# A change to a kernel

A Trainium2 kernel in raw Bass. Each change is traced through the code before it is run; then its result is given, and at the end why.

## The inputs

From the reference program:

~~~python
D_MODEL = 1024
BATCH = 1
SEQ = 512
DEPTH = 2
N_MEM = 256
D_MIX = D_MODEL
D_DIFF = D_MIX // 2
N_DIFF_HEADS = 4
DIFF_V_DIM = D_DIFF // N_DIFF_HEADS
DIFF_QK_DIM = DIFF_V_DIM // 2
ROPE_DIM = DIFF_QK_DIM // 4
ROPE_THETA = 500000.0
D_GMLP = D_MIX - D_DIFF
N_GMLP_GROUPS = 4
GMLP_GROUP_DIM = D_GMLP // N_GMLP_GROUPS
CHUNK = 128
Q_BLOCK = 128
N_CROSS_HEADS = 4
CROSS_HEAD_DIM = D_MODEL // N_CROSS_HEADS
D_FF = ((8 * D_MODEL // 3 + 255) // 256) * 256
D_IN = 3 * D_DIFF + 2 * D_GMLP
NORM_EPS = 1e-6
NEG_INF = -1e30
kernel_name = 'hybrid_diffattn_gmlp_macaron'
_drawn_inputs = setup_inputs
def setup_inputs(seed: int = 0) -> dict:
    key = jax.random.key(seed)
    ks = jax.random.split(key, 32)
    f32 = jnp.float32
    def nrm(k, shape, fan_in):
        return jax.random.normal(k, shape, f32) * (fan_in ** -0.5)
    def gain(k, shape):
        return 1.0 + 0.02 * jax.random.normal(k, shape, f32)
    L = DEPTH
    return {
        'x': jax.random.normal(ks[0], (BATCH, SEQ, D_MODEL), f32),
        'mem': jax.random.normal(ks[1], (BATCH, N_MEM, D_MODEL), f32),
        'positions': jnp.broadcast_to(jnp.arange(SEQ, dtype=jnp.int32)[None, :], (BATCH, SEQ)),
        'ffn1_norm': gain(ks[2], (L, D_MODEL)),
        'ffn1_wgu': nrm(ks[3], (L, D_MODEL, 2 * D_FF), D_MODEL),
        'ffn1_wd': nrm(ks[4], (L, D_FF, D_MODEL), D_FF),
        'mix_norm': gain(ks[5], (L, D_MODEL)),
        'w_in': nrm(ks[6], (L, D_MODEL, D_IN), D_MODEL),
        'lam_q1': 0.1 * jax.random.normal(ks[7], (L, DIFF_QK_DIM), f32),
        'lam_k1': 0.1 * jax.random.normal(ks[8], (L, DIFF_QK_DIM), f32),
        'lam_q2': 0.1 * jax.random.normal(ks[9], (L, DIFF_QK_DIM), f32),
        'lam_k2': 0.1 * jax.random.normal(ks[10], (L, DIFF_QK_DIM), f32),
        'subln': gain(ks[11], (L, DIFF_V_DIM)),
        'gmlp_ln_g': gain(ks[12], (L, N_GMLP_GROUPS, GMLP_GROUP_DIM)),
        'gmlp_ln_b': 0.02 * jax.random.normal(ks[13], (L, N_GMLP_GROUPS, GMLP_GROUP_DIM), f32),
        'gmlp_ws': nrm(ks[14], (L, N_GMLP_GROUPS, CHUNK, CHUNK), CHUNK),
        'gmlp_bs': gain(ks[15], (L, N_GMLP_GROUPS, CHUNK)),
        'w_out': nrm(ks[16], (L, D_MIX, D_MODEL), D_MIX),
        'cross_norm': gain(ks[17], (L, D_MODEL)),
        'mem_norm': gain(ks[18], (L, D_MODEL)),
        'cross_wq': nrm(ks[19], (L, D_MODEL, D_MODEL), D_MODEL),
        'cross_wkv': nrm(ks[20], (L, D_MODEL, 2 * D_MODEL), D_MODEL),
        'cross_wo': nrm(ks[21], (L, D_MODEL, D_MODEL), D_MODEL),
        'ffn2_norm': gain(ks[22], (L, D_MODEL)),
        'ffn2_wgu': nrm(ks[23], (L, D_MODEL, 2 * D_FF), D_MODEL),
        'ffn2_wd': nrm(ks[24], (L, D_FF, D_MODEL), D_FF),
        'final_norm': gain(ks[25], (D_MODEL,)),
    }
def setup_inputs(seed=0):
    import zlib
    import numpy as np
    out = dict(_drawn_inputs(seed))
    spreads = {}
    factors = {'ffn1_norm': 4.313,
     'lam_q2': 5.189,
     'subln': 4.606,
     'gmlp_ln_g': 8.0,
     'gmlp_ln_b': 8.0,
     'gmlp_bs': 5.954,
     'cross_norm': 8.0,
     'mem_norm': 8.0,
     'ffn2_norm': 6.488,
     'final_norm': 2.816}
    for name, (base, spread) in spreads.items():
        noise = np.random.default_rng([zlib.crc32(name.encode()), seed]).standard_normal(out[name].shape)
        drawn = base * np.exp(spread * noise) if base else spread * noise
        out[name] = __import__('jax').numpy.asarray(drawn.astype(out[name].dtype))
    for name, factor in factors.items():
        out[name] = (out[name] * factor).astype(out[name].dtype)
    return out
~~~

## The kernel

This version passes the check below. Parts that the changes do not touch are left out, as marked.

~~~python
import math
from contextlib import ExitStack
import numpy as np
import concourse.bass as bass
from concourse import mybir
P = 128
D = 1024
S = 512
M = 256
LAYERS = 2
FF = 2816
KT = D // P
# ... lines 13 to 16 left out
HEADS = 4
# ... lines 18 to 40 left out
FAST = 18
WHOLE = HT - FAST
CHUNKS = 8
FFN_UNITS = 20
def fast_tile(q):
    return WHOLE + q
def chunk_tiles(c):
    return [2 * c, 2 * c + 1] if c < 2 else [3 * c - 2, 3 * c - 1, 3 * c]
# ... lines 49 to 55 stand in the diff
        order += [("S", q), ("DA", c + 1), ("S", q + 1), ("DB", c + 1), ("S", q + 2)]
    return [unit for unit in order if unit[0] != "S" or unit[1] < FAST]
FFN_ORDER = ffn_order()
FFN_AT = {name: n for n, name in enumerate(name for name in FFN_ORDER if name[0] != "S")}
assert len(FFN_AT) == FFN_UNITS == GV - UP1 == UNITS - UP2 and len(FFN_ORDER) == FFN_UNITS + FAST
# ... lines 61 to 74 left out
def macaron_kernel(nc, x, mem, positions, ffn1_norm, ffn1_wgu, ffn1_wd, mix_norm, w_in,
# ... lines 76 to 86 left out
    with ctx:
# ... lines 88 to 133 left out
        raw = sb("raw", [P, 2, 2048])
        w_hi_at = top[0]
        w_hi = sb("w_hi", [P, 2, 2048], f32r)
        top[0] += 256
        w_lo_at = top[0]
        w_lo = sb("w_lo", [P, 2, 2048], f32r)
# ... lines 140 to 156 left out
        wn_hi = sb("wn_hi", [P, 1536], f32r, sh + 32 * K1)
        wn_lo = sb("wn_lo", [P, 1536], f32r, sh + 38 * K1)
        hid_hi = sb("hid_hi", [P, 5, S], f32r, sh + 44 * K1)
        hid_lo = sb("hid_lo", [P, 5, S], f32r, sh + 54 * K1)
# ... lines 161 to 163 left out
        more_hi = sb("more_hi", [P, 2, 1536], f32r, sh + 64 * K1 + 64)
# ... lines 165 to 233 left out
        w_rounded = sem("w_rounded")
        w_split = sem("w_split")
        w_used = sem("w_used")
# ... lines 237 to 253 left out
        rb_ready = sem("rb_ready")
# ... lines 255 to 281 left out
        n_read = sem("n_read")
        n_done = sem("n_done")
        wn_rounded = sem("wn_rounded")
        wn_ready = sem("wn_ready")
        d_done = sem("d_done")
        d_read = sem("d_read")
# ... lines 288 to 353 left out
        def unit_no(L, u, i=0, per=2):
            return L * UNITS + u + per * i
        def used(L, u, i=0, per=2):
            return unit_no(L, u, i, per) + 3
# ... lines 358 to 365 left out
        def whole_no(F, i):
            return F * WHOLE + i + 1
        def fast_no(F, q):
            return F * FAST + q + 1
        def step_no(F, q, n):
            return (F * FAST + q) * 3 + n
        def d_no(F, c, m):
            return (F * CHUNKS + c) * KT + m + 1
# ... lines 374 to 391 stand in the diff
            b = (p % 2) * 256
            return raw[:, u % 2, 0:tiles * 512].rearrange("p (t c) -> p t c", c=512)[:, :, b:b + 256]
        def unit_half(w, half):
# ... lines 395 to 399 left out
        def _(sp):
            def load(L, u, i, per, parts):
                assert len(parts) == 2
                sp.wait_ge(w_split, unit_no(L, u, i, per) + 1)
# ... lines 404 to 407 left out
            def first_load():
                for half in range(2):
                    for g in range(2):
# ... lines 411 to 413 left out
                        sp.dma_start(dst, src.rearrange("(k p) c -> p k c", p=P)).then_inc(first_loaded[half], 16)
            def load_down(L, u, tiles, half, wd):
                sp.wait_ge(w_split, unit_no(L, u) + 1)
                n = len(tiles)
                dst = raw[:, u % 2, 0:n * 512].rearrange("p (t c) -> p t c", c=512)
                for a, b in ((0, n - 1), (n - 1, n)):
                    src = wd[L, (tiles[0] + a) * P:(tiles[0] + b) * P, half * 512:(half + 1) * 512]
                    sp.dma_start(dst[:, a:b, :], src.rearrange("(t p) c -> p t c", p=P)).then_inc(w_loaded[u % 2], 16)
            def ffn_loads(L, up, wgu, wd):
                F = 2 * L + (up == UP2)
# ... lines 424 to 430 stand in the diff
                        for a, c in ((1024, col), (0, col + FF)):
                            sp.dma_start(sraw[i % 2][:, a:a + 1024].rearrange("p (k c) -> p k c", c=P),
                                         wgu[L, :, c:c + P].rearrange("(k p) c -> p k c", p=P)).then_inc(s_loaded[i % 2], 16)
                        continue
                    u = up + FFN_AT[kind, i]
                    if (L, u) == (0, 0):
                        first_load()
                    elif kind == "N":
# ... lines 439 to 453 left out
            for t in range(ST):
                sp.dma_start(x_in[:, t, :], x[0, t * P:(t + 1) * P, :]).then_inc(x_loaded[t], 16)
# ... lines 456 to 467 left out
            for n in range(2):
                for c in range(2):
                    for t in (2 * n, 2 * n + 1):
                        sp.wait_ge(fin_ready if t % 2 == 0 else fin_ready_v, 2 * n + c + 1)
                        sp.dma_start(out[0, t * P:(t + 1) * P, c * 512:(c + 1) * 512], o_sb[:, t, c * 512:(c + 1) * 512])\
                          .then_inc(out_stored, 16)
            sp.wait_ge(out_stored, 16 * ST * 2)
        @block.gpsimd
        def _(pool):
# ... lines 477 to 481 left out
            pool.affine_select(out=ident[:, :], in_=ident[:, :], compare_op=ALU.not_equal, fill=1.0,
                               base=0, pattern=[[-1, P]], channel_multiplier=1).then_inc(setup_pool, 1)
# ... lines 484 to 499 left out
            def stage_sums(L, stage, stats_before):
                if L * 4 + stats_before > 1:
                    pool.wait_ge(stat_done, L * 4 + stats_before - 1)
                if stage in (0, 3):
                    pool.wait_ge(second_forms, fast_no(2 * L + stage // 3, FAST - 1))
# ... lines 505 to 508 left out
            for L in range(0, LAYERS):
# ... lines 510 to 513 left out
                pool.affine_select(out=wsr[:, :, :], in_=wsr[:, :, :], compare_op=ALU.is_ge, fill=0.0,
                                   base=0, pattern=[[0, HEADS], [-1, P]], channel_multiplier=1)\
# ... lines 516 to 537 left out
        def _(act):
# ... lines 539 to 565 left out
            def copy_rb(n, bank):
                act.wait_ge(rb_done, n)
                act.activation(rb[:, :], ps[:, bank, :], ACT.Copy).then_inc(rb_ready, 1)
            def round_masks():
                act.wait_ge(setup_pool, 6)
                act.wait_ge(setup_dve, 1)
                up, down = slice(0, 64), slice(64, P)
# ... lines 573 to 580 left out
            def first_unit(half):
                act.wait_ge(first_loaded[half], 32)
                act.activation(unit_half(w_hi, half), unit_half(raw, half), ACT.Copy)\
                   .then_inc((half_rounded, w_rounded)[half], 1)
# ... lines 585 to 604 left out
            def ffn(L, f, up, stage, rb_no, gain, next_gain, next_unit):
                F = 2 * L + f
                base = unit_no(L, up)
                at_first = (L, f) == (0, 0)
# ... lines 609 to 612 left out
                def pair_scaled(k):
                    if k >= 2:
                        act.wait_ge(t_made, F * 12 + 3 * (k - 1))
                    for b in range(2):
                        last = act.activation(tb[:, k % 2, b, :], h[:, k + 4 * b, :], ACT.Copy,
                                              scale=gains[:, gain + k + 4 * b:gain + k + 4 * b + 1])
                    last.then_inc(t_scaled, 1)
                def pair_rounded(k):
                    act.wait_ge(t_made, F * 12 + 3 * k + 3)
                    act.activation(t_hi[:, k, :, :], t_raw[:, k, :, :], ACT.Copy).then_inc(t_rounded, 1)
                def slot_round(kind, i, slot, size):
                    u = wait_raw(kind, i)
                    act.activation(w_hi[:, slot, 0:size], raw[:, u % 2, 0:size], ACT.Copy).then_inc(w_rounded, 1)
                def whole_silu(i):
                    act.wait_ge(n_gated, whole_no(F, i))
                    act.activation(Gn[:, :], Gn[:, :], ACT.Silu).then_inc(n_silu, 1)
                def whole_hid(i):
                    act.wait_ge(n_read, whole_no(F, i))
                    act.activation(hid_hi[:, hid_slot(i), :], Gn[:, :], ACT.Copy).then_inc(hid_rounded, 1)
                def fast_silu_(q):
                    act.wait_ge(x_read, fast_no(F, q))
# ... lines 634 to 641 stand in the diff
                def first_plain(q):
                    wait_sraw(q)
# ... lines 644 to 650 stand in the diff
                        act.wait_ge(first_product, step_no(F, q - 1, 3))
                    act.wait_ge(form_summed, 3 * (fast_no(F, q) - 1) + 2)
                    act.activation(form_hi[:, 1024:2048], sums[:, 2:4, :].rearrange("p a c -> p (a c)"), ACT.Copy)\
                       .then_inc(first_rounded, 1)
                def second_set(q):
                    if q < 2:
                        act.wait_ge(n_done, F + 1)
                    else:
                        act.wait_ge(second_product, step_no(F, q - 2, 3))
                    act.activation(more_hi[:, q % 2, 1024:1536], sraw[q % 2][:, 512:1024], ACT.Copy).then_inc(second_rounded, 1)
                    act.wait_ge(form_summed, 3 * fast_no(F, q))
                    act.activation(more_hi[:, q % 2, 0:1024], sums[:, 0:2, :].rearrange("p a c -> p (a c)"), ACT.Copy)\
                       .then_inc(second_rounded, 1)
                def copy_y(q):
                    act.wait_ge(first_product, step_no(F, q, 1))
                    if q >= 2:
                        act.wait_ge(hid_ready, hid_no(F, fast_tile(q - 2)))
                    else:
                        act.wait_ge(t_ready, F * 4 + 4)
                    act.activation(G[:, q % 2, 0:HS], ps[:, pair(q) + 1, HS:S], ACT.Copy).then_inc(y_copied, 1)
# ... lines 671 to 678 left out
                def third_round(half):
                    u = wait_raw("N", 3)
                    act.activation(n3_half(n3_hi, half), n3_half(raw[:, u % 2, :], half), ACT.Copy).then_inc(wn_rounded, 1)
# ... lines 682 to 744 stand in the diff
                        copy_c(n - 1)
                    copy_b(n)
                    if r == 0:
                        down_round(c, 1)
                    if r == 2:
                        down_round(c + 1, 0)
                    if n + 1 < FAST:
                        first_sums(n + 1)
                    if n < 2:
                        down_round(1, 2 + n)
                    if r == 0:
                        down_round(c, 2)
                    if r == 1:
                        down_round(c, 3)
                    if n:
                        fast_silu_(n - 1)
                    if n + 1 < FAST:
                        second_set(n + 1)
                final = (L, f) == (LAYERS - 1, 1)
                fast_hid(FAST - 2)
                copy_c(FAST - 1)
# ... lines 766 to 772 stand in the diff
                def round_next(n):
                    u = next_unit + n
                    act.wait_ge(w_loaded[n], 32 * (L * (UNITS // 2) + u // 2 + 1))
                    if n:
                        act.wait_ge(s_split, fast_no(F, FAST - 1))
                    else:
                        act.wait_ge(first_product, step_no(F, FAST - 1, 3))
                    act.activation(w_hi[:, n, :], raw[:, n, :], ACT.Copy).then_inc(w_rounded, 1)
                if not final:
                    round_next(0)
                act.wait_ge(second_forms, fast_no(F, FAST - 1))
# ... lines 784 to 792 left out
            for L in range(0, LAYERS):
# ... lines 794 to 807 left out
                act.wait_ge(w_used, used(L, GV + 1))
# ... lines 809 to 826 left out
                act.wait_ge(w_used, used(L, QQ + 1))
# ... lines 828 to 836 left out
                act.wait_ge(w_used, used(L, KK + 1))
# ... lines 838 to 890 left out
                def exponentials(s):
                    qb, b = s % 4, s % 2
                    N = (qb + 1) * P
# ... lines 894 to 990 left out
        def _(dve):
# ... lines 992 to 1017 left out
            def mean_square(n, bank, col=0):
                dve.wait_ge(stat_done, n - 1)
                dve.tensor_scalar(msq[:, :], ps[:, bank, col:col + ST], 1.0 / D, EPS, ALU.mult, ALU.add)\
                   .then_inc(ms_ready, 1)
# ... lines 1022 to 1096 left out
            def ffn(L, f, up, stage, stat_no, next_gain, next_unit):
                F = 2 * L + f
                base = unit_no(L, up)
                final = (L, f) == (LAYERS - 1, 1)
                def pair_made(k):
                    dve.wait_ge(t_scaled, F * 4 + k + 1)
                    no = F * 12 + 3 * k
                    b = [tb[:, k % 2, a // 2, (a % 2) * HS:(a % 2 + 1) * HS] for a in range(4)]
                    t = [t_raw[:, k, n, :] for n in range(4)]
                    dve.tensor_tensor(out=t[0], in0=b[0], in1=b[1], op=ALU.subtract)
                    dve.tensor_tensor(out=t[2], in0=b[1], in1=b[3], op=ALU.subtract).then_inc(t_made, 1)
                    dve.wait_ge(t_made, no + 1)
                    dve.tensor_tensor(out=t[1], in0=t[2], in1=b[0], op=ALU.subtract).then_inc(t_made, 1)
                    dve.wait_ge(t_made, no + 2)
                    dve.tensor_tensor(out=t[3], in0=t[1], in1=b[2], op=ALU.add).then_inc(t_made, 1)
                def pair_low(k):
                    dve.wait_ge(t_rounded, F * 4 + k + 1)
                    dve.tensor_tensor(out=t_lo[:, k, :, :], in0=t_raw[:, k, :, :], in1=t_hi[:, k, :, :].bitcast(f32),
                                      op=ALU.subtract).then_inc(t_ready, 1)
                def slot_low(n, kind, i, slot, size):
                    u = up + FFN_AT[kind, i]
                    dve.wait_ge(w_rounded, base + n)
                    dve.tensor_tensor(out=w_lo[:, slot, 0:size], in0=raw[:, u % 2, 0:size],
                                      in1=w_hi[:, slot, 0:size].bitcast(f32), op=ALU.subtract).then_inc(w_split, 1)
                def banks(i):
                    return 2 * min(i, 3)
                def whole_gate(i):
                    if i < 3:
                        dve.wait_ge(w_used, base + i + 3)
                    else:
                        dve.wait_ge(n_done, F + 1)
                    if i:
                        dve.wait_ge(hid_ready, hid_no(F, i - 1))
                    dve.tensor_tensor(out=Gn[:, :], in0=ps[:, banks(i), :], in1=rb[:, :], op=ALU.mult).then_inc(n_gated, 1)
                def whole_scale(i):
                    dve.wait_ge(n_silu, whole_no(F, i))
                    dve.tensor_tensor(out=Gn[:, :], in0=Gn[:, :], in1=rb[:, :], op=ALU.mult).then_inc(n_scaled, 1)
                def whole_product(i):
                    dve.wait_ge(n_scaled, whole_no(F, i))
                    dve.tensor_tensor(out=Gn[:, :], in0=ps[:, banks(i) + 1, :], in1=Gn[:, :], op=ALU.mult)\
                       .then_inc(n_read, 1)
# ... lines 1138 to 1142 left out
                def whole_low(i):
                    hid_low(i, Gn[:, :])
# ... lines 1145 to 1154 left out
                def up1(q):
                    dve.wait_ge(first_product, step_no(F, q, 3))
                    dve.wait_ge(c_copied, fast_no(F, q))
                    dve.tensor_tensor(out=U[:, q % 2, HS:S], in0=ps[:, pair(q) + 1, 0:HS], in1=U[:, q % 2, HS:S],
                                      op=ALU.subtract).then_inc(u1_read, 1)
# ... lines 1160 to 1163 left out
                def up0(q):
                    dve.wait_ge(second_product, step_no(F, q, 3))
                    dve.wait_ge(b_copied, fast_no(F, q))
                    dve.tensor_tensor(out=U[:, q % 2, 0:HS], in0=ps[:, pair(q) + 1, 0:HS], in1=U[:, q % 2, 0:HS],
                                      op=ALU.subtract).then_inc(u0_read, 1)
# ... lines 1169 to 1177 left out
                def form_sums(q):
                    dve.wait_ge(s_loaded[q % 2], 32 * (F * (FAST // 2) + q // 2 + 1))
# ... lines 1180 to 1190 left out
                def first_plain(q):
                    dve.wait_ge(first_rounded, 2 * (fast_no(F, q) - 1) + 1)
                    dve.tensor_tensor(out=form_lo[:, 0:1024], in0=sraw[q % 2][:, 1024:2048],
                                      in1=form_hi[:, 0:1024].bitcast(f32), op=ALU.subtract).then_inc(first_forms, 1)
                def first_sums(q):
                    dve.wait_ge(first_rounded, 2 * fast_no(F, q))
                    dve.tensor_tensor(out=form_lo[:, 1024:2048], in0=sums[:, 2:4, :].rearrange("p a c -> p (a c)"),
                                      in1=form_hi[:, 1024:2048].bitcast(f32), op=ALU.subtract).then_inc(first_forms, 1)
                def second_plain(q):
                    dve.wait_ge(second_rounded, 2 * (fast_no(F, q) - 1) + 1)
                    dve.tensor_tensor(out=more_lo[:, q % 2, 1024:1536], in0=sraw[q % 2][:, 512:1024],
                                      in1=more_hi[:, q % 2, 1024:1536].bitcast(f32), op=ALU.subtract).then_inc(s_split, 1)
                def second_sums(q):
                    dve.wait_ge(second_rounded, 2 * fast_no(F, q))
                    dve.tensor_tensor(out=more_lo[:, q % 2, 0:1024], in0=sums[:, 0:2, :].rearrange("p a c -> p (a c)"),
                                      in1=more_hi[:, q % 2, 0:1024].bitcast(f32), op=ALU.subtract).then_inc(second_forms, 1)
                def third_split(half):
                    u = up + FFN_AT["N", 3]
                    dve.wait_ge(wn_rounded, wn_rounded_no(F, 1 + half))
                    dve.tensor_tensor(out=n3_half(n3_lo, half), in0=n3_half(raw[:, u % 2, :], half),
                                      in1=n3_half(n3_hi, half).bitcast(f32), op=ALU.subtract)\
# ... lines 1212 to 1221 stand in the diff
                    if c:
                        dve.wait_ge(d_read, d_read_no(F, c - 1, m))
                    dve.scalar_tensor_tensor(out=h[:, m, :], in0=ps[:, down_bank(c, m), :], scalar=0.5, in1=h[:, m, :],
                                             op0=ALU.mult, op1=ALU.add).then_inc(d_read, 1)
                def add_gap(n, gap):
                    c, ends = gap_ends(n, gap)
                    for m in ends:
                        add_part(c, m)
                def add_last(m):
                    dve.wait_ge(d_done, d_no(F, CHUNKS - 1, m))
                    dve.wait_ge(d_read, d_read_no(F, CHUNKS - 2, m))
# ... lines 1233 to 1294 stand in the diff
                        second_plain(n)
                        if n == 4:
                            down_split(c, 0)
                        if n >= 2:
                            hid_low(fast_tile(n - 2), G[:, n % 2, :])
                        second_sums(n)
                        gate0(n)
                    gate0_scale(n)
                    if n + 1 < FAST:
                        first_plain(n + 1)
# ... lines 1305 to 1311 stand in the diff
                    if r == 2:
                        down_split(c + 1, 0)
                    if n + 1 < FAST:
                        first_sums(n + 1)
                    add_gap(n, 1)
                    if n < 2:
                        down_split(1, 2 + n)
                    if r == 0:
                        down_split(c, 2)
# ... lines 1321 to 1334 left out
                dve.wait_ge(w_rounded, base + FFN_UNITS)
# ... lines 1336 to 1341 left out
                fast_product_(FAST - 1)
                add_gap(FAST, 2)
                down_split(CHUNKS - 1, 1)
                hid_low(fast_tile(FAST - 1), G[:, (FAST - 1) % 2, :])
                def after_add(m):
                    no = tile_no(L, stage, m)
                    if final:
                        dve.wait_ge(h_ready, no)
                        dve.tensor_scalar(scaled[:, m, :], h[:, m, :], gains[:, G_FINAL + m:G_FINAL + m + 1], None, ALU.mult)\
# ... lines 1351 to 1364 stand in the diff
            for L in range(0, LAYERS):
                count = [0]
                def link(ins):
# ... lines 1368 to 1372 left out
                mean_square(L * 4 + 2, 7)
# ... lines 1374 to 1426 left out
                dve.tensor_tensor(out=wsT_lo[:, :, :], in0=ps[:, 5, :].rearrange("p (g c) -> p g c", c=P),
                                  in1=wsT_hi[:, :, :].bitcast(f32), op=ALU.subtract).then_inc(wsT_ready, 1)
# ... lines 1429 to 1431 left out
                def scale_gu(half, bank):
                    dve.wait_ge(w_used, used(L, GU + half))
                    if half == 0:
                        dve.wait_ge(rb_ready, L * 3 + 2)
# ... lines 1436 to 1493 left out
                def maxima(s):
                    qb, b = s % 4, s % 2
                    N = (qb + 1) * P
# ... lines 1497 to 1507 left out
                def attn_weights(s):
                    hd, qb, b = s // 4, s % 4, s % 2
                    N = (qb + 1) * P
# ... lines 1511 to 1633 left out
        def _(pe):
# ... lines 1635 to 1675 left out
            def ffn(L, f, up, stage):
                F = 2 * L + f
                base = unit_no(L, up)
                start_of_all = (L, f) == (0, 0)
                final = (L, f) == (LAYERS - 1, 1)
                def wait_split(kind, i):
                    pe.wait_ge(w_split, base + FFN_AT[kind, i] + 3)
                def whole_unit(i, hook=None, waits=False):
# ... lines 1684 to 1686 left out
                    else:
                        wait_split("N", i)
                    for k in range(KT):
# ... lines 1690 to 1693 left out
                        if in_halves and k == 4:
                            wait_split("N", i)
# ... lines 1696 to 1699 left out
                    last.then_inc(w_used, 1)
# ... lines 1701 to 1703 left out
                def third_unit():
                    pe.wait_ge(wn_ready, wn_no(F, 1))
                    pe.wait_ge(rb_ready, L * 3 + (1 if f == 0 else 3))
                    pe.wait_ge(n_read, whole_no(F, 0))
                    for k in range(KT):
                        if k == 4:
                            wait_split("N", 3)
                        for g in range(2):
                            a = g * 1024 + k * P
                            last = product(ps[:, 6 + g, :], n3_hi[:, a:a + P], n3_lo[:, a:a + P],
                                           hn_hi[:, k, :], hn_lo[:, k, :], k == 0, k == KT - 1)
                    last.then_inc(n_done, 1)
                def down_tile(bank, t, weights, first, stop):
                    b = hid_slot(t)
# ... lines 1718 to 1734 stand in the diff
                    tiles = chunk_tiles(c)
                    for m, t in gaps[g]:
# ... lines 1737 to 1743 stand in the diff
                                pe.wait_ge(d_read, d_read_no(F, c, m - 2))
                            else:
# ... lines 1746 to 1752 stand in the diff
                            pe.wait_ge(hid_ready, hid_no(F, tiles[t]))
                        a = quarter_at(p, len(tiles)) + t * 256 + (m % 2) * P
                        last = down_tile(down_bank(c, m), tiles[t], (wn_hi[:, a:a + P], wn_lo[:, a:a + P]),
                                         t == 0, t == len(tiles) - 1)
                        if t == len(tiles) - 1:
                            last.then_inc(d_done, 1)
                def last_chunk():
                    c = CHUNKS - 1
                    tiles = chunk_tiles(c)
                    def one(m, n):
                        if m < 4:
                            a = (m // 2) * 768 + n * 256 + (m % 2) * P
                            weights = wn_hi[:, a:a + P], wn_lo[:, a:a + P]
                        else:
# ... lines 1767 to 1773 stand in the diff
                        for m in range(2):
                            one(m, n)
                    wait_split("DA", c)
                    for m in (2, 3):
                        pe.wait_ge(d_read, d_read_no(F, c - 1, m + 4))
                        for n in range(2):
                            one(m, n)
                    pe.wait_ge(hid_ready, hid_no(F, tiles[2]))
                    for m in range(4):
                        one(m, 2).then_inc(d_done, 1)
                    for m in range(4, KT):
                        pe.wait_ge(h_ready, tile_no(L, stage, m - 4))
                        if m == 4:
                            wait_split("DB", CHUNKS - 1)
# ... lines 1788 to 1797 left out
                        for n in range(3):
                            last = one(m, n)
                            if m == KT - 1 and n == 0:
                                last.then_inc(w_used, FFN_UNITS - 3)
                        last.then_inc(d_done, 1)
# ... lines 1803 to 1810 left out
                def fast_step(q, *parts):
                    b = q % 2
                    X, W, Y = ps[:, pair(q), 0:HS], ps[:, pair(q) + 1, 0:HS], ps[:, pair(q) + 1, HS:S]
                    form, more = (form_hi, form_lo), (more_hi[:, b, :], more_lo[:, b, :])
# ... lines 1815 to 1818 left out
                    if 1 in parts:
                        pe.wait_ge(first_forms, 2 * fast_no(F, q) - 1)
                        if q >= 3:
# ... lines 1822 to 1830 stand in the diff
                        pe.wait_ge(first_forms, 2 * fast_no(F, q))
                        pe.wait_ge(g0_read, fast_no(F, q))
                        if q == 0:
# ... lines 1834 to 1849 left out
                    token_sums((L * STAGES + stage) * 9, 6)
                whole_unit(0, {4: send_rb} if start_of_all else {5: sum_tokens} if f == 0 else None, True)
                if f == 1:
# ... lines 1853 to 1860 stand in the diff
                    if n:
                        fast_step(n - 1, 4)
                    gap(n, 0)
                    if n < FAST:
# ... lines 1865 to 1880 left out
            def token_unit(L, u, s, bank, n_tok, src_hi, src_lo, stage=None, wait=None):
# ... lines 1882 to 1892 left out
                return last.then_inc(w_used, 1)
# ... lines 1894 to 1903 left out
            for L in range(0, LAYERS):
# ... lines 1905 to 1926 left out
                last.then_inc(w_used, 1)
# ... lines 1928 to 2023 left out
                for s in range(19):
                    late = s % 4 == 1 and s > 1
                    if s < 16:
                        hd, qb, b = s // 4, s % 4, s % 2
                        N = (qb + 1) * P
# ... lines 2029 to 2195 left out
~~~

## The check

Each version is built for the chip and then run in the instruction-level simulator with its race detector on. The run must end, and the outputs must be finite and agree with the reference within bounds. A version can fail by a data race, a semaphore race, a deadlock, NaN or inf, wrong values, a read of memory that it has not written, or a refusal by the build. The simulator fills memory that was never written with NaN and refuses most reads of bytes that still belong to an earlier tile.

## Change 1, to the kernel above

~~~diff
--- before.py
+++ after.py
@@ -49,7 +49,7 @@
 def chunk_of(t):
     return t // 2 if t < 4 else 2 + (t - 4) // 3
 def ffn_order():
-    order = [("N", 0), ("N", 1), ("N", 2), ("DA", 0), ("DB", 0), ("N", 3), ("DA", 1), ("S", 0), ("S", 1),
+    order = [("N", 0), ("N", 1), ("N", 2), ("N", 3), ("DA", 0), ("DB", 0), ("S", 0), ("DA", 1), ("S", 1),
              ("DB", 1), ("DA", 2), ("S", 2), ("S", 3), ("DB", 2), ("S", 4), ("S", 5)]
     for c in range(2, CHUNKS - 1):
         q = 3 * c
@@ -374,18 +374,21 @@
         def d_read_no(F, c, m):
             return (F * (CHUNKS - 1) + c) * KT + m + 1
         def wn_no(F, n):
-            return F * 14 + n
+            return F * 16 + n
         def wn_rounded_no(F, n):
-            return F * 28 + n
+            return F * 32 + n
         def down_bank(c, m):
             if c in (0, CHUNKS - 1):
                 return 4 * (c > 0) + m % 4
-            return 4 + m if c == 1 and m < 4 else 6 + m % 2
+            return m if c == 1 and m < 2 else 6 + m % 2
         def pair(q):
             return 2 * ((q + 1) % 3)
         def quarter_at(p, tiles):
             return (0, 512, 1024, 0)[p] if tiles == 2 else (p % 2) * 768
-        def quarter(w, p, tiles):
+        def piece(w, spare, c, p):
+            tiles = len(chunk_tiles(c))
+            if (c, p) == (0, 3):
+                return spare[:, 4, :].rearrange("p (t c) -> p t c", c=256)
             a = quarter_at(p, tiles)
             return w[:, a:a + tiles * 256].rearrange("p (t c) -> p t c", c=256)
         def raw_quarter(u, p, tiles):
@@ -424,7 +427,7 @@
                 for kind, i in FFN_ORDER:
                     if kind == "S":
                         if i < 2:
-                            sp.wait_ge(d_done, d_no(F, 0, 3))
+                            sp.wait_ge(w_used, used(L, up + 1))
                         else:
                             sp.wait_ge(s_split, fast_no(F, i - 2))
                         col = fast_tile(i) * P
@@ -634,8 +637,7 @@
                     act.activation(G[:, q % 2, :], G[:, q % 2, :], ACT.Silu).then_inc(fast_silu, 1)
                 def fast_hid(q):
                     act.wait_ge(fast_prod, fast_no(F, q))
-                    if q:
-                        act.wait_ge(d_done, d_no(F, chunk_of(fast_tile(q) - 5), KT - 1))
+                    act.wait_ge(d_done, d_no(F, chunk_of(fast_tile(q) - 5) if q else 0, KT - 1))
                     act.activation(hid_hi[:, hid_slot(fast_tile(q)), :], G[:, q % 2, :], ACT.Copy).then_inc(hid_rounded, 1)
                 def wait_sraw(q):
                     act.wait_ge(s_loaded[q % 2], 32 * (F * (FAST // 2) + q // 2 + 1))
@@ -644,7 +646,7 @@
                     if q:
                         act.wait_ge(first_product, step_no(F, q - 1, 1))
                     else:
-                        act.wait_ge(d_done, d_no(F, 0, KT - 1))
+                        act.wait_ge(w_used, base + 5)
                     act.activation(form_hi[:, 0:1024], sraw[q % 2][:, 1024:2048], ACT.Copy).then_inc(first_rounded, 1)
                 def first_sums(q):
                     if q:
@@ -682,63 +684,63 @@
                 def down_round(c, p):
                     u = wait_raw("DA" if p < 2 else "DB", c)
                     if c == 1:
-                        if p == 3:
-                            act.wait_ge(d_done, d_no(F, 1, 1))
-                    elif p < 2:
+                        act.wait_ge(d_done, d_no(F, 0, 2 * p + 1) if p < 3 else d_no(F, 1, 1))
+                    elif c and p < 2:
                         act.wait_ge(d_done, d_no(F, c - 1, KT - 1 if c == 2 else 5 + 2 * p))
-                    else:
+                    elif c:
                         act.wait_ge(d_done, d_no(F, c, 2 * p - 3))
-                    tiles = len(chunk_tiles(c))
-                    act.activation(quarter(wn_hi, p, tiles), raw_quarter(u, p, tiles), ACT.Copy).then_inc(wn_rounded, 1)
+                    act.activation(piece(wn_hi, hid_hi, c, p), raw_quarter(u, p, len(chunk_tiles(c))), ACT.Copy)\
+                       .then_inc(wn_rounded, 1)
                 def round_third():
                     act.wait_ge(w_used, base + 3)
                     slot_round("N", 2, 0, 2048)
+                def first_pairs():
+                    pair_scaled(0)
+                    pair_scaled(1)
+                    pair_rounded(0)
+                    pair_rounded(1)
                 if at_first:
                     act.wait_ge(setup_act, 1)
                     copy_rb(rb_no, 6)
                     round_third()
-                    whole_silu(0)
-                    whole_hid(0)
-                pair_scaled(0)
-                pair_scaled(1)
-                pair_rounded(0)
-                pair_rounded(1)
-                if not at_first:
+                    third_round(0)
+                    third_round(1)
+                else:
+                    first_pairs()
                     round_third()
+                    third_round(0)
+                    third_round(1)
                     copy_rb(rb_no, 7)
-                    whole_silu(0)
-                    whole_hid(0)
-                act.wait_ge(w_used, base + 4)
-                slot_round("DA", 0, 1, 1024)
+                whole_silu(0)
+                whole_hid(0)
+                down_round(0, 0)
                 whole_silu(1)
+                down_round(0, 1)
                 whole_hid(1)
+                if at_first:
+                    first_pairs()
                 pair_scaled(2)
                 pair_scaled(3)
-                act.wait_ge(w_used, base + 5)
-                slot_round("DB", 0, 0, 1024)
+                pair_rounded(2)
+                pair_rounded(3)
+                down_round(0, 2)
+                down_round(0, 3)
                 whole_silu(2)
                 whole_hid(2)
-                third_round(0)
-                pair_rounded(2)
-                third_round(1)
-                pair_rounded(3)
                 first_plain(0)
                 first_sums(0)
+                whole_silu(3)
+                second_set(0)
+                whole_hid(3)
                 down_round(1, 0)
                 down_round(1, 1)
                 for n in range(FAST):
                     c, r = gap_products(n)[0], (n - 4) % 3 if n >= 4 else None
-                    if n == 0:
-                        whole_silu(3)
-                        copy_y(0)
-                        whole_hid(3)
-                        second_set(0)
-                    else:
-                        if n == 4:
-                            down_round(c, 0)
-                        if n >= 2:
-                            fast_hid(n - 2)
-                        copy_y(n)
+                    if n == 4:
+                        down_round(c, 0)
+                    if n >= 2:
+                        fast_hid(n - 2)
+                    copy_y(n)
                     if n + 1 < FAST:
                         first_plain(n + 1)
                     if n:
@@ -766,7 +768,7 @@
                 down_round(CHUNKS - 1, 0)
                 u = wait_raw("DB", CHUNKS - 1)
                 act.wait_ge(second_product, step_no(F, FAST - 2, 3))
-                act.activation(more_hi[:, 0, :], raw[:, u % 2, 0:1536], ACT.Copy).then_inc(w_rounded, FFN_UNITS - 5)
+                act.activation(more_hi[:, 0, :], raw[:, u % 2, 0:1536], ACT.Copy).then_inc(w_rounded, FFN_UNITS - 3)
                 fast_silu_(FAST - 1)
                 down_round(CHUNKS - 1, 1)
                 fast_hid(FAST - 1)
@@ -1212,10 +1214,9 @@
                        .then_inc((wn_ready, w_split)[half], 1)
                 def down_split(c, p):
                     u = up + FFN_AT["DA" if p < 2 else "DB", c]
-                    dve.wait_ge(wn_rounded, wn_rounded_no(F, 3 + 4 * (c - 1) + p))
-                    tiles = len(chunk_tiles(c))
-                    dve.tensor_tensor(out=quarter(wn_lo, p, tiles), in0=raw_quarter(u, p, tiles),
-                                      in1=quarter(wn_hi, p, tiles).bitcast(f32), op=ALU.subtract)\
+                    dve.wait_ge(wn_rounded, wn_rounded_no(F, 3 + 4 * c + p))
+                    dve.tensor_tensor(out=piece(wn_lo, hid_lo, c, p), in0=raw_quarter(u, p, len(chunk_tiles(c))),
+                                      in1=piece(wn_hi, hid_hi, c, p).bitcast(f32), op=ALU.subtract)\
                        .then_inc((wn_ready, w_split)[p % 2], 2 if (c, p) == (CHUNKS - 1, 1) else 1)
                 def add_part(c, m):
                     dve.wait_ge(d_done, d_no(F, c, m))
@@ -1233,62 +1234,65 @@
                     dve.scalar_tensor_tensor(out=h[:, m, :], in0=ps[:, down_bank(CHUNKS - 1, m), :], scalar=0.5,
                                              in1=h[:, m, :], op0=ALU.mult, op1=ALU.add).then_inc(h_ready, 1)
                 at_first = (L, f) == (0, 0)
-                def first_hid():
-                    slot_low(3, "N", 2, 0, 2048)
-                    dve.wait_ge(rb_ready, L * 3 + (1 if f == 0 else 3))
-                    whole_gate(0)
-                    whole_scale(0)
-                    whole_product(0)
-                    whole_low(0)
-                if at_first:
-                    first_hid()
-                pair_made(0)
-                pair_made(1)
+                def first_pairs():
+                    pair_made(0)
+                    pair_made(1)
+                    if not at_first:
+                        mean_square(stat_no, 6)
+                    pair_low(0)
+                    pair_low(1)
                 if not at_first:
-                    mean_square(stat_no, 6)
-                pair_low(0)
-                pair_low(1)
-                if not at_first:
-                    first_hid()
+                    first_pairs()
+                slot_low(3, "N", 2, 0, 2048)
+                dve.wait_ge(rb_ready, L * 3 + (1 if f == 0 else 3))
+                whole_gate(0)
+                third_split(0)
+                whole_scale(0)
+                whole_product(0)
+                third_split(1)
+                whole_low(0)
                 whole_gate(1)
-                slot_low(4, "DA", 0, 1, 1024)
+                down_split(0, 0)
                 whole_scale(1)
                 whole_product(1)
+                down_split(0, 1)
                 whole_low(1)
+                if at_first:
+                    first_pairs()
                 pair_made(2)
-                whole_gate(2)
-                slot_low(5, "DB", 0, 0, 1024)
-                whole_scale(2)
-                add_part(0, 0)
-                whole_product(2)
-                add_part(0, 1)
-                whole_low(2)
-                add_part(0, 2)
-                add_part(0, 3)
-                third_split(0)
                 pair_made(3)
-                third_split(1)
                 pair_low(2)
                 pair_low(3)
-                add_part(0, 4)
-                add_part(0, 5)
+                down_split(0, 2)
+                whole_gate(2)
+                down_split(0, 3)
+                whole_scale(2)
+                whole_product(2)
                 form_sums(0)
-                for m in range(6, KT):
-                    add_part(0, m)
+                whole_low(2)
                 first_plain(0)
                 first_sums(0)
+                whole_gate(3)
+                second_plain(0)
+                whole_scale(3)
+                add_part(0, 0)
+                whole_product(3)
+                add_part(0, 1)
+                second_sums(0)
+                add_part(0, 2)
+                whole_low(3)
+                add_part(0, 3)
                 down_split(1, 0)
+                add_part(0, 4)
+                down_split(1, 1)
+                add_part(0, 5)
+                add_part(0, 6)
+                add_part(0, 7)
                 for n in range(FAST):
                     c, r = gap_products(n)[0], (n - 4) % 3 if n >= 4 else None
                     if n == 0:
-                        whole_gate(3)
-                        down_split(1, 1)
-                        whole_scale(3)
-                        whole_product(3)
+                        form_sums(1)
                         gate0(0)
-                        second_plain(0)
-                        whole_low(3)
-                        second_sums(0)
                     else:
                         if n >= 2:
                             fast_product_(n - 2)
@@ -1305,7 +1309,7 @@
                     if n:
                         up1(n - 1)
                     add_gap(n, 0)
-                    if n + 1 < FAST:
+                    if n and n + 1 < FAST:
                         form_sums(n + 1)
                     if r == 0:
                         down_split(c, 1)
@@ -1351,14 +1355,17 @@
                            .then_inc(hn_ready, 1)
                     else:
                         low_tile(no, m, L * KT + next_gain + m)
-                add_last(0)
-                add_last(1)
+                for m in range(4):
+                    add_last(m)
+                    if m == 2:
+                        after_add(0)
+                after_add(1)
                 if not final:
                     split_unit(L, next_unit)
-                after_add(0)
-                for m in range(2, KT):
+                for m in range(4, KT):
                     add_last(m)
-                    after_add(m - 1)
+                    after_add(m - 2)
+                after_add(KT - 2)
                 after_add(KT - 1)
                 if not final:
                     split_unit(L, next_unit + 1)
@@ -1718,17 +1725,20 @@
                     return product(ps[:, bank, :], weights[0], weights[1], hid_hi[:, b, :], hid_lo[:, b, :], first, stop)
                 def first_chunk():
                     pe.wait_ge(hid_ready, hid_no(F, 1))
-                    pe.wait_ge(n_read, whole_no(F, 1))
                     for m in range(KT):
-                        if m % 4 == 0:
-                            wait_split("DA" if m == 0 else "DB", 0)
+                        p = m // 2
                         if m >= 4:
                             pe.wait_ge(d_read, d_read_no(F, 0, m - 4))
-                        slot = 1 if m < 4 else 0
-                        for n in range(2):
-                            a = n * 512 + (m % 4) * P
-                            last = down_tile(m % 4, n, (w_hi[:, slot, a:a + P], w_lo[:, slot, a:a + P]),
-                                             n == 0, n == 1)
+                        if m % 2 == 0:
+                            if p % 2 == 0:
+                                pe.wait_ge(wn_ready, wn_no(F, 2 + p // 2))
+                            else:
+                                wait_split("DA" if p == 1 else "DB", 0)
+                        for t in range(2):
+                            a = (quarter_at(p, 2) if p < 3 else 0) + t * 256 + (m % 2) * P
+                            weights = (wn_hi[:, a:a + P], wn_lo[:, a:a + P]) if p < 3 else \
+                                      (hid_hi[:, 4, a:a + P], hid_lo[:, 4, a:a + P])
+                            last = down_tile(m % 4, t, weights, t == 0, t == 1)
                         last.then_inc(d_done, 1)
                 def gap(n, g):
                     c, gaps = gap_products(n)
@@ -1737,7 +1747,7 @@
                         p = m // 2
                         if t == 0:
                             if c == 1 and m < 2:
-                                pe.wait_ge(n_read, whole_no(F, 2))
+                                pe.wait_ge(d_read, d_read_no(F, 0, m + 4))
                             elif c == 1 and m < 4:
                                 pe.wait_ge(n_read, whole_no(F, 3))
                             elif m >= 2:
@@ -1746,7 +1756,7 @@
                                 pe.wait_ge(d_read, d_read_no(F, c - 1, m + 6))
                             if m % 2 == 0:
                                 if p % 2 == 0:
-                                    pe.wait_ge(wn_ready, wn_no(F, 2 * c + p // 2))
+                                    pe.wait_ge(wn_ready, wn_no(F, 2 + 2 * c + p // 2))
                                 else:
                                     wait_split("DA" if p == 1 else "DB", c)
                         if m == 0:
@@ -1767,7 +1777,7 @@
                             a = n * 512 + (m % 4) * P
                             weights = more_hi[:, 0, a:a + P], more_lo[:, 0, a:a + P]
                         return down_tile(down_bank(c, m), tiles[n], weights, n == 0, n == 2)
-                    pe.wait_ge(wn_ready, wn_no(F, 2 * c))
+                    pe.wait_ge(wn_ready, wn_no(F, 2 + 2 * c))
                     pe.wait_ge(u0_read, fast_no(F, FAST - 2))
                     for n in range(2):
                         pe.wait_ge(hid_ready, hid_no(F, tiles[n]))
@@ -1822,9 +1832,9 @@
                             pe.wait_ge(x_read, fast_no(F, q - 3))
                             pe.wait_ge(u0_read, fast_no(F, q - 3))
                         elif q == 1:
-                            pe.wait_ge(d_read, d_read_no(F, 1, 1))
+                            pe.wait_ge(n_read, whole_no(F, 2))
                         else:
-                            pe.wait_ge(d_read, d_read_no(F, 0, KT - 1))
+                            pe.wait_ge(d_read, d_read_no(F, 0, KT - 1) if q == 0 else d_read_no(F, 1, 1))
                         fast_part(X, 0, form, block(0, 0), True)
                         fast_part(Y, 512, form, block(1, 0), True).then_inc(first_product, 1)
                     if 2 in parts:
@@ -1853,8 +1863,8 @@
                     sum_tokens()
                 whole_unit(1, None if start_of_all else {4: send_rb}, True)
                 whole_unit(2)
+                third_unit()
                 first_chunk()
-                third_unit()
                 for n in range(FAST + 1):
                     if n < FAST:
                         fast_step(n, 1)
~~~

### Trace

1. The diff, in order.
 - `ffn_order`: N3 moves to place 3, DA0/DB0 to 4/5, S0 before DA1.
 - `wn_no`/`wn_rounded_no`: strides become 16/32.
 - `down_bank`: chunk 1, m<2, uses banks 0/1.
 - `piece`: puts (0,3) in hid slot 4.
 - SP: the S0/S1 gate becomes `w_used`.
 - ACT: `fast_hid(0)` gains a `d_done` wait; `first_plain(0)` waits on `w_used`; the `down_round` waits and the prologue order change; the last `w_rounded` increment is 17.
 - DVE: `down_split`, prologue, `form_sums(1)` and tail order change.
 - PE: `first_chunk` weights, the `gap` waits, the `fast_step` waits, and `third_unit` before `first_chunk`.

2. Does every stream still total correctly?
 - `w_rounded`: N0 and N1 come from the previous phase, N2 gives 1 and the end gives 17, so 20. `slot_low(3, ...)` waits base+3, which N2 meets.
 - `w_split`: N2 gives base+5, `third_split(1)` base+6, `down_split(0,1)` base+7, (0,3) base+8, (1,1) base+9. `wait_split` is base+FFN_AT+3: N3 base+6, DA0 base+7, DB0 base+8, DA1 base+9. They match. The sum is 2+2+14+2 = 20.
 - `w_used`: three units plus 17 make 20.

3. `wn_ready`: `third_split(0)` is 1, (0,0) 2, (0,2) 3, (1,0) 4. PE waits 2+p//2 for chunk 0 and 2+2c+p//2 later; c=1, p=0 gives 4. The last chunk, c=7, waits 16, and the total is 1+14+1 = 16. `wn_rounded`: 2+28+2 = 32. `down_split` waits 3+4c+p: 3 for the first, 32 for (7,1). The new strides agree.

4. Are weights overwritten while in use? Chunk 0 puts p=0,1,2 at columns 0, 512, 1024 of wn and p=3 in hid slot 4, whose 512 columns hold 2×256. PE reads `hid_hi[:, 4, a:a+P]` with a up to 384. `down_round(1,p)` for p<3 waits d_done(0,2p+1), exactly the last reader of that piece. p=3 reuses column 0 and waits d_done(1,1). Chunk 2, p=0, waits d_done(1,7). `wn_lo` is written after `wn_rounded`, so it inherits each wait.

5. Hid slot 4: tile 4 is the first fast tile and the next writer. `fast_hid(0)` now waits d_done(0,7), and `hid_lo` follows `hid_rounded`. Earlier FFN readers on PE precede N0 in matmul order, and ACT waits `w_used, base + 3` first. This closes, for the printed users.

6. PSUM.
 - N0..N3 use banks 0/1, 2/3, 4/5, 6/7.
 - `first_chunk` uses m%4. Its dropped n_read(1) wait is implied by hid_ready(1): `whole_low(1)` needs the rounding, which waits n_read(1).
 - For m≥4, d_read(0,m-4) is kept.
 - Chunk 1, m=0,1, in banks 0/1, waits d_read(0,4/5), the last use there. m=2,3 in banks 6/7 wait n_read(3).
 - `fast_step`: pair(0)=2,3 waits d_read(0,7); pair(1)=4,5 waits n_read(2); pair(2)=0,1 waits d_read(1,1), covering chunk 1. q≥3 follows its q-3 readers.
 - `third_unit` writes 6/7 after `rb_ready`, which follows the read of bank 7 and, through the statistic chain, bank 6. The Trainium skill's PSUM page makes any two engines on one bank and quadrant a collision; these waits separate them.

7. Is S0 loaded too early? It now waits used(L, up+1) = base+4, N1 complete, so slot 1 of w is free. `first_plain(0)` waits base+5, N2 complete, so slot 0 is free. The placement of `sraw` and `form_hi` is left out. The old gates (DA0 in slot 1, DB0 in slot 0) and `round_next` fit sraw in slot 1 and form in slot 0, and chunk 0 no longer uses w.

8. Could the prologue deadlock?
 - SP: the N3 load needs the N1 split; DA0 needs N2's; DB0 needs N3's; S0 needs N1 used; DA1 needs DA0's split; DB1 needs DB0's. Each is produced earlier.
 - DVE reaches `whole_gate(3)`, needing n_done; `third_unit` needs n_read(0), wn_ready 1 and base+6, all earlier on DVE.
 - `second_plain(0)` needs `second_set(0)`, after `whole_silu(3)`, after `whole_gate(3)`: no loop.
 - `add_part(0,0)` needs hid_ready(1) and wn_ready 2, both past.
 - `whole_low(3)` needs n_read(3), past. `down_split(1,1)` needs ACT past d_done(0,3), whose products do not await any d_read.
 - `add_part(0,7)` needs d_read(0,3), already issued. Then `fast_step(0,1)` starts.
 - In the loop, `form_sums(1)` needs only S1 and the reuse of sums.

9. Sums reuse: `form_sums(1)` is written at n=0. ACT's reads by `first_sums(0)` and `second_set(0)` are complete because DVE waited on their rounding counts in `first_sums(0)` and `second_sums(0)`. DVE's own readers precede it on the queue, and the wait of `form_sums(1)` on `second_forms` covers them.

10. h: `add_part(0,0)` rewrites a tile that `pair_scaled` reads. `pair_made(3)` precedes it and waits t_scaled 4, so all scaled reads are over. For the first FFN the pairs are later but still before any add.

11. Does early `third_round` overwrite a live n3 region? The lines placing n3 are left out. The old `second_set(0)` waiting n_done points to `more`, last read by the previous FFN's last chunk, before N0. The old order had wn chunk 1, form and sums written before `third_unit` ended, so n3 shares none of them. A share with t_raw cannot be excluded from printed lines.

12. Tail: `add_last` 0..3 with `after_add(0)` after m=2, then `after_add(1)`; m=4..7 pair with `after_add` 2..5, then 6 and 7. All eight run in order. PE m=4 needs h_ready of tile 0, given by `add_last(0)`. `split_unit` needs `round_next(0)`, which awaits only first_product, so it closes.

13. Weighing: counts, banks and queues agree and no certain fault appears. The riskiest new access is chunk 0's fourth piece in hid slot 4, closed by `act.wait_ge(d_done, d_no(F, chunk_of(fast_tile(q) - 5) if q else 0, KT - 1))`. Residual doubt sits in hidden aliases of n3 and sums. The forecast is a pass.

Verdict before the run: it passes the check (chance of passing: 82 in 100).

### Result

The version passed the check. It also gave the right result on a Trainium2 chip.

## Why change 1 passed

A near version deadlocked:

~~~text
DeadlockException: Deadlock detected!
simulate(): machine quiescent with 8 timeline(s) still parked — deadlock:
  Core 0: ACT waits for DVE, DVE waits for ACT.
  Core 0: ACT is stuck at I-1709 (Activation, kernel.py:637): x_read (Sem162) is 17 and must be >= 18. DVE I-5370 (TensorTensor, kernel.py:1164) would add 1, but comes 1 instruction after I-5368, where DVE is stuck; 54 more instructions would add to it.
  Core 0: DVE is stuck at I-5368 (TensorTensor, kernel.py:1341): w_rounded (Sem120) is 18 and must be >= 20. ACT I-1718 (Activation, kernel.py:782) would add 1, but comes 6 instructions after I-1709, where ACT is stuck; 71 more instructions would add to it.
[cut]
~~~

From that version to this one:

~~~diff
--- before.py
+++ after.py
@@ -769,5 +769,5 @@
                 u = wait_raw("DB", CHUNKS - 1)
                 act.wait_ge(second_product, step_no(F, FAST - 2, 3))
-                act.activation(more_hi[:, 0, :], raw[:, u % 2, 0:1536], ACT.Copy).then_inc(w_rounded, FFN_UNITS - 5)
+                act.activation(more_hi[:, 0, :], raw[:, u % 2, 0:1536], ACT.Copy).then_inc(w_rounded, FFN_UNITS - 3)
                 fast_silu_(FAST - 1)
                 down_round(CHUNKS - 1, 1)
~~~

The easiest place to break is the `w_rounded` count. The change removes `slot_round("DA", 0, 1, 1024)` and `slot_round("DB", 0, 0, 1024)`. Each added 1 to `w_rounded`, while their replacements through `down_round` add to `wn_rounded`. DVE still runs `dve.wait_ge(w_rounded, base + FFN_UNITS)`, so the closing increment on the copy into `more_hi[:, 0, :]` must grow from 15 to 17. The line that holds is `.then_inc(w_rounded, FFN_UNITS - 3)`: in the first FFN, 2 + 1 + 17 = 20.

The near version differs only there. Its sum is 2 + 1 + 15 = 18, exactly the message's "is 18 and must be >= 20" at DVE I-5368. ACT, already past that copy, is stuck at I-1709, where `x_read` is 17 and must be 18. DVE I-5370 would supply that, one instruction after the stuck I-5368. The next `w_rounded` increment, ACT I-1718, lies behind I-1709. So each engine waits for the other. The rule comes from the code: producers of a cumulative semaphore must reach each absolute count before anything that depends on the waiter. The message confirms it. The old kernel was protected by the two removed increments: 2 + 3 + 15 = 20.

The trace in hindsight. The forecast was right. Step 2 decided it: "N2 gives 1 and the end gives 17, so 20", the count the near version misses by 2.

Step 11 is false at "The old order had wn chunk 1": its pieces 2 and 3 came after `whole_silu(3)`, hence after `n_done`; only the rounding of pieces 0 and 1 and the split of piece 0 could precede the end of `third_unit`, since the old `down_split(1, 1)` stood after `whole_gate(3)`.

Step 12 is false at "awaits only first_product": `round_next(0)` also waits on `w_loaded[0]`.

Steps 5, 7, 9 and 11 lean on left-out placements, `hid_slot` or sums code. The pass shows no harm from the open n3 and `t_raw` doubt in the simulated run, and the chip gave the right result; the aliases themselves remain unprinted.

To carry over. When a change moves work off a semaphore that is waited on by absolute count, re-add every remaining increment up to each wait, and check that the closing lump increment makes up the removed ones before the engines' next mutual wait.
